# A change to a kernel

A Trainium2 kernel in Tile. Each change is traced through the code before it is run; then its result is given, and at the end why.

## The inputs

From the reference program:

~~~python
D_MODEL = 1024
BATCH = 1
SEQ = 512
DEPTH = 2
DEC_BATCH = 1
DEC_SEQ = 256
PAST_LEN = 128
GRID_W = 64
CHUNK = 128
A_WIDTH = D_MODEL // 2
A_GROUPS = 4
A_GROUP_DIM = A_WIDTH // A_GROUPS
NA_HEADS = 8
NA_HEAD_DIM = (D_MODEL - A_WIDTH) // NA_HEADS
NA_WIDTH = NA_HEADS * NA_HEAD_DIM
NA_KH_MAX = 8
NA_KW = 16
DIFF_HEADS = 8
DIFF_HEAD_DIM = D_MODEL // DIFF_HEADS // 2
DIFF_WIDTH = DIFF_HEADS * 2 * DIFF_HEAD_DIM
D_FF = 4 * D_MODEL
Q_BLOCK = 128
LN_EPS = 1e-5
DEEPNORM_ALPHA = (2 * DEPTH) ** 0.25
DEEPNORM_BETA = (8 * DEPTH) ** -0.25
kernel_name = "hybrid_gmlp_natten_diffattn_encoder"
_first_inputs = setup_inputs
_narrow_inputs = setup_inputs
~~~

The reference program's inputs, by name, type and shape:

~~~text
x_prompt: float32 [1, 512, 1024]
x_sample: float32 [1, 256, 1024]
l0_w_in: float32 [1024, 2560]
l0_w_out: float32 [1024, 1024]
l0_gate_ln_g: float32 [512]
l0_gate_ln_b: float32 [512]
l0_w_spatial: float32 [4, 128, 128]
l0_b_spatial: float32 [4, 128]
l0_na_rpb: float32 [8, 15, 31]
l0_ln1_g: float32 [1024]
l0_ln1_b: float32 [1024]
l0_w_ff1: float32 [1024, 4096]
l0_w_ff2: float32 [4096, 1024]
l0_ln2_g: float32 [1024]
l0_ln2_b: float32 [1024]
l1_w_in: float32 [1024, 3072]
l1_w_out: float32 [1024, 1024]
l1_lambda_q1: float32 [64]
l1_lambda_k1: float32 [64]
l1_lambda_q2: float32 [64]
l1_lambda_k2: float32 [64]
l1_subln_g: float32 [128]
l1_ln1_g: float32 [1024]
l1_ln1_b: float32 [1024]
l1_w_ff1: float32 [1024, 4096]
l1_w_ff2: float32 [4096, 1024]
l1_ln2_g: float32 [1024]
l1_ln2_b: float32 [1024]
~~~

## The kernel

This version passes the check below. Parts that the changes do not touch are left out, as marked.

~~~python
import math
from contextlib import ExitStack
import numpy as np
import concourse.bass as bass
import concourse.tile as tile
from concourse import mybir
from concourse.masks import make_identity
F32 = mybir.dt.float32
F32R = mybir.dt.float32r
AF = mybir.ActivationFunctionType
ALU = mybir.AluOpType
P = 128
D = 1024
NK = 8
NP, NS = 512, 256
NT = NP + NS
TT = NT // P
SPANS = [(0, 384), (384, 768)]
THIRDS = [(0, 256), (256, 512), (512, 768)]
NHEAD = 8
DH = 64
GRID_W = 64
KW = 16
RPB_R, RPB_C = 15, 31
BLK = (16, 32)
ROWS = (8, 4)
ROWLEN = (64, 128)
PAD = (17, 48)
RPB_ROWS = (15, 7)
DFF = 4096
EPS = 1e-5
ALPHA = 4.0 ** 0.25
LAM_INIT = 0.8 - 0.6 * math.exp(-0.3)
BIG = 1e30
HALVES = ((slice(0, DH), slice(DH, P)), (slice(DH, P), slice(0, DH)))
def flat(*lists):
    return [q for l in lists for q in l]
def weave(main, fill, held=0, free=0, lead=1.0, pre=0, ready=lambda fn: True):
    total_m, total_f = sum(c for c, _ in main), sum(c for c, _ in fill)
    done, i = 0.0, 0
    used = 0.0
    while used < pre and i < len(fill):
        used += fill[i][0]
        fill[i][1]()
        i += 1
    for n, (c, fn) in enumerate(main):
        fn()
        done += c
        while i < (len(fill) if n + 1 >= held else min(free, len(fill))) and used * total_m < done * total_f * lead and ready(fill[i][1]):
            used += fill[i][0]
            fill[i][1]()
            i += 1
    for _, fn in fill[i:]:
        fn()
def run(jobs):
    for _, fn in jobs:
        fn()
class Trunk:
    def __init__(self, ctx, tc, a, outs):
        self.ctx, self.tc, self.nc, self.a, self.outs = ctx, tc, tc.nc, a, outs
        nc = self.nc
        keep = ctx.enter_context(tc.tile_pool(name="keep", bufs=1))
        self.keep = keep
        self.psum = ctx.enter_context(
            tc.tile_pool(name="psum", bufs=1, space=bass.MemoryType.PSUM))
        self.small = ctx.enter_context(tc.tile_pool(name="small", bufs=1))
        self.wpool = ctx.enter_context(tc.tile_pool(name="wpool", bufs=1))
        self.xH = keep.tile([P, NK, NT], F32R, name="xh")
        self.xL = keep.tile([P, NK, NT], F32R, name="xl")
        self.nat = [keep.tile([P, D], F32, name=f"nat{t}") for t in range(TT)]
        self.ones = keep.tile([P, P], F32, name="ones")
        nc.vector.memset(self.ones, 1.0 / P)
        self.ident = keep.tile([P, P], F32, name="ident")
        make_identity(nc, self.ident)
        self.eps = keep.tile([P, 1], F32, name="eps")
        nc.vector.memset(self.eps, EPS)
        self.inv = keep.tile([P, 1], F32, name="inv")
        nc.vector.memset(self.inv, -1.0 / D)
        self.half = keep.tile([P, 1], F32, name="half")
# ... lines 80 to 84 left out
        self.hpool = ctx.enter_context(tc.tile_pool(name="hscr", bufs=1, space=bass.MemoryType.DRAM))
        self.edge = ctx.enter_context(tc.tile_pool(name="edge", bufs=1, side="right"))
        self.edge.tile([P, 8], F32, name="edge")
    def uid(self, s):
        self.n += 1
        return f"{s}{self.ph}_{self.n}"
    def bank(self, tag="ps"):
        return self.psum.tile([P, 512], F32, tag=tag, name=self.uid(tag), bufs={"ps": 3, "pa": 5}[tag])
    def warm(self, n):
        ps = self.bank("pa")[:, :P]
        for _ in range(n):
            self.nc.tensor.matmul(ps, self.ones, self.ones, start=True, stop=True)
    def stat(self, w=1):
        return self.small.tile([P, w], F32, tag=f"st{w}", name=self.uid("st"), bufs=20)
    def tok(self, t):
        return slice(t * P, (t + 1) * P)
    def mm3(self, ps, lh, ll, rh, rl, start, stop, more=False):
        kw = dict(skip_group_check=True) if more else {}
        mm = self.nc.tensor.matmul
        mm(ps, lh, rh, start=start, stop=False, **kw)
        mm(ps, lh, rl, start=False, stop=False, **kw)
        mm(ps, ll, rh, start=False, stop=stop, **kw)
    def split(self, src, hi, lo):
        self.nc.scalar.copy(hi, src)
        self.nc.vector.tensor_sub(lo, src, hi.bitcast(F32))
    def weights(self, src, pool=None, spare=False, parts=1, between=None):
        nc = self.nc
        raw = self.wpool.tile([P, D], F32, tag="raw", name=self.uid("raw"), bufs=3)
        if pool is None:
            hi, lo = [self.wpool.tile([P, D], F32R, tag="w", name=self.uid(n), bufs=8) for n in ("wh", "wl")]
        else:
            hi, lo = [pool.tile([P, D], F32R, tag="w2", name=self.uid(n)) for n in ("wh", "wl")]
        for i in range(parts):
            cs = slice(i * D // parts, (i + 1) * D // parts)
            nc.sync.dma_start(raw[:, cs], src[:, cs])
            nc.scalar.copy(hi[:, cs], raw[:, cs])
            (nc.gpsimd if spare else nc.vector).tensor_tensor(lo[:, cs], raw[:, cs], hi[:, cs].bitcast(F32), op=ALU.subtract)
            if between and i == 0:
                between()
        return hi, lo
    def proj_span(self, ws, a, b, evac, step=1):
        box = {}
        def q(k0):
            def f():
                if k0 == 0:
                    box["ps"] = self.bank()[:, :b - a]
                for k in range(k0, k0 + step):
                    wh, wl = [w[:, k * P:(k + 1) * P] for w in ws()]
                    self.mm3(box["ps"], wh, wl, self.xH[:, k, a:b], self.xL[:, k, a:b], k == 0, k == NK - 1)
                if k0 + step == NK:
                    evac(box["ps"], a, b)
            return f
        return [(1.28 * (b - a) * step, q(k)) for k in range(0, NK, step)]
    def row(self, t, vec, n=D):
        self.nc.sync.dma_start(t, bass.AP(tensor=vec.tensor, offset=vec.offset, ap=[[0, P], [1, n]]))
    def col(self, vec, name):
        t = self.keep.tile([P, 1], F32, name=name)
        self.nc.sync.dma_start(t, bass.AP(tensor=vec.tensor, offset=vec.offset, ap=[[1, P], [1, 1]]))
        return t
    def power(self, var, scale=1.0):
        ve, rs = self.stat(), self.stat()
        self.nc.vector.tensor_scalar(ve, var, scale, EPS, op0=ALU.mult, op1=ALU.add)
        self.pow = self.nc.gpsimd.tensor_tensor(rs, ve, self.half, op=ALU.pow)
        return rs
    def gate_norm(self, ps, xs, junk, g, b):
        nc = self.nc
        means, rs = [], []
        for p, x in zip(ps, xs):
            sm = self.stat()
            means.append(self.stat())
            nc.scalar.activation(x, p, AF.Gelu_apprx_tanh, accum_out=sm)
            nc.vector.tensor_scalar(means[-1], sm, -1.0 / 512, None, op0=ALU.mult)
        for x, mean, p in zip(xs, means, ps[:4] + [junk(), junk()]):
            sq = self.stat()
            nc.scalar.activation(p, x, AF.Square, bias=mean, scale=1.0, accum_out=sq)
            rs.append(self.power(sq, 1.0 / 512))
        for x, mean, r in zip(xs, means, rs):
            nc.vector.scalar_tensor_tensor(x, x, mean, g, op0=ALU.add, op1=ALU.mult)
            nc.vector.scalar_tensor_tensor(x, x, r, b, op0=ALU.mult, op1=ALU.add)
            yield
    def norm(self, x, sums, junk, g, b):
        nc = self.nc
        mean, sq = self.stat(), self.stat()
        nc.vector.scalar_tensor_tensor(mean, sums[0], sums[1], self.inv, op0=ALU.add, op1=ALU.mult)
        nc.scalar.activation(junk, x, AF.Square, bias=mean, scale=1.0, accum_out=sq)
        rs = self.power(sq, 1.0 / D)
        nc.vector.scalar_tensor_tensor(x, x, mean, g, op0=ALU.add, op1=ALU.mult)
        nc.vector.scalar_tensor_tensor(x, x, rs, b, op0=ALU.mult, op1=ALU.add)
    def last_norm(self, x, sums, part, g, b, junk, dst):
        nc = self.nc
        first, sq1 = part
# ... lines 176 to 187 left out
        for h in (one, two):
            nc.vector.scalar_tensor_tensor(x[:, h], x[:, h], rs, b[:, h], op0=ALU.mult, op1=ALU.add)
            nc.sync.dma_start(dst[:, h], x[:, h])
    def first_half(self, x, total, junk):
        mean, sq = self.stat(), self.stat()
        self.nc.vector.tensor_scalar(mean, total, -2.0 / D, None, op0=ALU.mult)
        self.nc.scalar.activation(junk[:, :512], x[:, :512], AF.Square, bias=mean, scale=1.0, accum_out=sq)
        return mean, sq
    def turn(self, t):
        nc = self.nc
        cs = self.tok(t)
        def q(i):
            def f():
                ps = self.bank("pa")
                for j in range(4):
                    k = 4 * i + j
                    nc.tensor.transpose(ps[:, j * P:(j + 1) * P], self.nat[t][:, k * P:(k + 1) * P], self.ident)
                self.split(ps.rearrange("p (k c) -> p k c", c=P),
                           self.xH[:, 4 * i:4 * i + 4, cs], self.xL[:, 4 * i:4 * i + 4, cs])
            return f
        return [(440, q(i)) for i in range(2)]
    def nat_group(self, ws, act, t, nh, first, total=None):
        nc = self.nc
        cs = slice(nh * 512, nh * 512 + 512)
        ps = self.bank()
# ... lines 213 to 221 left out
        else:
            nc.vector.scalar_tensor_tensor(x, ps, 1.0, x, op0=ALU.mult, op1=ALU.add, accum_out=total)
    def nat_quanta(self, ws, n, act, first):
        return [(656 * n, lambda t=t, nh=nh: self.nat_group(ws, act, t, nh, first))
                for t in range(TT) for nh in range(2)]
    def nat_last(self, ws, act, gb, junk, lag=2, out=False):
        nc = self.nc
        g, b = gb
# ... lines 230 to 252 left out
    def load_gb(self, pool, tag, g, b):
        out = []
        for v in (g, b):
            out.append(pool.tile([P, D], F32, tag=tag, name=self.uid("gb")))
            self.row(out[-1], v)
        return out
    def after_norm(self, jobs):
        left = TT - len(self.turns)
        for i, (a, b) in enumerate(THIRDS):
            while left < 2 * i + 2:
                run(self.turns.pop(0))
                left += 1
            for ws, spans in jobs:
                run(spans(a, b))
                if self.turns:
                    run(self.turns.pop(0))
                    left += 1
    def lazy(self, fn):
        box = []
        def get():
            if not box:
                box.append(fn())
            return box[0]
        return get
    def softmax_part(self, ps, bneg, pool, width):
        nc = self.nc
        p = pool.tile([P, self.pw], F32, tag="p", name=self.uid("p"))[:, :width]
        mn, sm, r = self.stat(), self.stat(), self.stat()
        nc.vector.tensor_tensor_reduce(out=p, in0=ps, in1=bneg, scale=1.0, scalar=3e38,
                                       op0=ALU.add, op1=ALU.min, accum_out=mn)
        nc.scalar.activation(p, p, AF.Exp, bias=mn, scale=-1.0, accum_out=sm)
        nc.vector.reciprocal(r, sm)
        return p, r, sm
    def keys(self, t):
        if t >= 4:
            return 0, 2, 4
        return (self.first[t], self.count[t], 0) if self.near else (0, 4, 0)
    def attention(self, pl, prob, values, emit):
# ... lines 291 to 294 left out
        def s(t):
            def f():
                p[t] = prob(t)
            return f
        def tr(t):
            def f():
                if "pt" not in box:
                    box["pt"] = [pl.tile([P, offs[-1]], F32R, tag="pt", name=self.uid("pt")) for _ in range(2)]
                    box["st"] = [pl.tile([P, 2, NS], F32R, tag="sp", name=self.uid("sp")) for _ in range(2)]
# ... lines 304 to 341 left out
        S = [(self.cost_s * (self.cost_r if t >= 4 else self.keys(t)[1] / 4) + (self.cost_x if t == 2 else 0), s(t))
             for t in range(TT)]
        T = [(self.cost_t * self.keys(t)[1], tr(t)) for t in range(TT)]
        V = [(1800 if self.near else 2600, pv(True)), (660 if self.near else 990, pv(False))]
        return S, T, V
    @staticmethod
    def runs(steps):
        out, i = [], 0
        while i < len(steps):
            j = i + 1
            while j < len(steps) and (j == i + 1 or steps[j] - steps[j - 1] == steps[i + 1] - steps[i]):
                j += 1
            out.append((i, j))
            i = j
        return out
    def qk_job(self, pool, src, scale, out, spare=False, stack=False):
        nc = self.nc
        ws = self.lazy(lambda: self.weights(src, spare=spare))
        def evac(ps, a, b):
            if "t" not in out:
                out["t"] = pool().tile([P, 2, NT], F32R, tag="h", name=self.uid("qk"))
            hi, lo = out["t"][:, 0, a:b], out["t"][:, 1, a:b]
            if stack:
                assert scale is not None or self.scored >= (3 if a == 0 else 5)
                for n, (own, other) in enumerate(HALVES):
                    hi = out["t"][own, n, a:b]
                    nc.scalar.activation(hi, ps[own], AF.Copy, scale=scale or 1.0)
                    if scale is None:
                        nc.scalar.copy(out["t"][other, n, a:b], ps[own])
                    else:
                        nc.vector.scalar_tensor_tensor(out["t"][other, n, a:b], ps[own], scale, hi.bitcast(F32),
                                                       op0=ALU.mult, op1=ALU.subtract)
                if scale is None:
                    for n, (own, _) in enumerate(HALVES):
                        nc.vector.tensor_sub(self.kl[own, n, a:b], ps[own], out["t"][own, n, a:b].bitcast(F32))
            elif scale is None:
                self.split(ps, hi, lo)
            else:
                nc.scalar.activation(hi, ps, AF.Copy, scale=scale)
                nc.vector.scalar_tensor_tensor(lo, ps, scale, hi.bitcast(F32), op0=ALU.mult, op1=ALU.subtract)
        def quanta(a, b):
            qs = self.proj_span(ws, a, b, evac)
            if stack and scale is None:
                qs[-1][1].after = 3 if a == 0 else 5
            return qs
        return ws, quanta
    def key_lows(self, pool):
        self.scored = TT
        self.kl = pool.tile([P, 2, NT], F32R, tag="kl", name=self.uid("kl"))
        for n, (_, other) in enumerate(HALVES):
            self.nc.gpsimd.memset(self.kl[other, n, :].bitcast(F32), 0.0)
    def v_job(self, pool, src, out, stack=False):
        ws = self.lazy(lambda: [self.weights(src[i]) for i in range(2)])
        def q(t, k0):
            def f():
                cs = self.tok(t)
                if "v" not in out:
                    if stack:
                        v = out["v"] = pool().tile([P, TT, 4, 2 * DH], F32R, tag="v", name=self.uid("v"))
                        out["parts"] = [v[:, :, :, s] for s in (slice(0, DH), slice(DH, 2 * DH))]
                    else:
                        out["v"] = [pool().tile([P, TT, 256], F32R, tag="v", name=self.uid("v")) for _ in range(2)]
# ... lines 404 to 409 left out
                if k0 == 4:
                    if stack:
                        self.split(out["ps"].rearrange("p (h d) -> p h d", d=DH), *[v[:, t] for v in out["parts"]])
                    else:
                        self.split(out["ps"], out["v"][0][:, t, :], out["v"][1][:, t, :])
            return f
        return ws, [(1320, q(t, k0)) for t in range(TT) for k0 in (0, 4)]
    def o_job(self, src, tiles, first):
        ws = self.lazy(lambda: [self.weights(s) for s in src])
        return ws, self.nat_quanta(ws, len(src), self.act_h(tiles), first)
    def act_h(self, tiles):
        return lambda j, t: (tiles()[j][:, 0, self.tok(t)], tiles()[j][:, 1, self.tok(t)])
    def fillers(self, per_unit):
        jobs = [(u, j) for u, js in enumerate(per_unit) for j in js]
        out = [[] for _ in per_unit]
        for i, (u, (ws, quanta)) in enumerate(jobs):
            if i == 0:
                out[u].append((0, ws))
            if i + 1 < len(jobs):
                out[u].append((0, jobs[i + 1][1][0]))
            out[u] += flat(*[quanta(a, b) for a, b in SPANS]) if callable(quanta) else quanta
        return out
    def pipeline(self, mains, fills, wait, lag=2):
        carry = []
        for u, (S, T, V) in enumerate(mains):
            main = S[:lag] + carry
            held = len(main)
            for t in range(lag, TT):
                main += [S[t], T[t - lag]]
            carry = T[TT - lag:] + V
            if u == len(mains) - 1:
                main += [(wait, fn) for _, fn in T[TT - lag:]]
                carry = V
            weave(main, fills[u], held, 12, 1.08 if self.near else 1.04, (1500 if self.near else 3600) if u else 0,
                  lambda fn: self.scored >= getattr(fn, "after", 0))
        run(carry)
    def side(self, name, side, bufs):
        guard = self.tc.tile_pool(name=name, bufs=1, side=side, reuse_waits="tile")
        m = guard.__enter__()
        class Side:
            tags = set(bufs)
            def tile(s, shape, dt, tag, name):
                return m.tile(shape, dt, tag=tag, name=name, bufs=bufs[tag])
            def end(s):
                guard.__exit__(None, None, None)
        return Side()
    @staticmethod
    def both(left, right):
        class Both:
            def tile(s, shape, dt, tag, name):
                return (right if tag in right.tags else left).tile(shape, dt, tag, name)
        return Both()
    def mix0(self, ahead):
        nc, a = self.nc, self.a
        left = self.side("m0l", "left", dict(h=9))
        right = self.side("m0r", "right", dict(v=1, p=4, pt=2, sp=2, tb=1, b=1, mk=1, kl=1))
        pl = self.both(left, right)
        qs, ks, vs = [{} for _ in range(4)], [{} for _ in range(4)], [{} for _ in range(2)]
        aT, bT = [], []
        def qjob(p):
            return self.qk_job(lambda: pl, a["wf0"][4 + p], -0.125, qs[p], stack=True)
        def kjob(p):
            return self.qk_job(lambda: pl, a["wf0"][8 + p], None, ks[p], stack=True)
        def vjob(g):
            return self.v_job(lambda: pl, a["wva0"][g], vs[g], True)
        def ojob(i, n, tiles, first):
            return self.o_job([a["wo0"][i + j] for j in range(n)], tiles, first)
        us = {}
        def ujob(g):
            ws = self.lazy(lambda: self.weights(a["wf0"][g]))
            def evac(ps, c, d):
                u = us[g, c] = pl.tile([P, 512], F32, tag="p", name=self.uid("u"))[:, :d - c]
                self.gelu = nc.scalar.activation(u, ps, AF.Gelu_apprx_tanh)
            return ws, flat(self.proj_span(ws, 0, NP, evac), self.proj_span(ws, NP, NT, evac))
        def mixed(g, sample):
            base, n, nb, w = (NP, 2, 2, 64) if sample else (0, 4, 4, 32)
            if not sample:
                aT.append(pl.tile([P, 2, NT], F32R, tag="h", name=self.uid("aT")))
            at = aT[g]
            cs = slice(base, base + n * P)
            mp = self.bank("pa")[:, :n * P]
            gs = slice((4 * sample + g) * P, (4 * sample + g + 1) * P)
            for j in range(n):
                i = 4 * sample + j
                nc.tensor.matmul(mp[:, j * P:(j + 1) * P], vc[i // 3][:, i % 3, g * P:(g + 1) * P],
                                 wsb[:, gs], start=True, stop=True)
            mx = pl.tile([P, 512], F32, tag="p", name=self.uid("mx"))[:, :n * P]
            bb = bsb[:, gs].rearrange("p (b s) -> p b s", s=w)[:, :, None, :].to_broadcast([P, nb, n, w])
            nc.vector.tensor_add(mx.rearrange("p (b t s) -> p b t s", t=n, s=w),
                                 mp.rearrange("p (t b s) -> p b t s", b=nb, s=w), bb)
            nc.vector.tensor_mul(mx, mx, us[g, base])
            self.split(mx, at[:, 0, cs], at[:, 1, cs])
        per = [[qjob(0), kjob(0)], [ujob(0)], [ujob(1)], [ujob(2)], [ujob(3)]]
        oA = ojob(2, 2, lambda: aT[2:4], False)
        per += [[vjob(0)], [qjob(1), kjob(1)], [ojob(0, 2, lambda: aT[:2], True)], [qjob(2), kjob(2)],
                [vjob(1)], [qjob(3), kjob(3)], [(oA[0], oA[1][:6])], [(oA[0], oA[1][6:])]]
        last = self.lazy(lambda: [self.weights(a["wo0"][4 + j], spare=True) for j in range(4)])
        fills = self.fillers(per)
        self.ph = "V"
        self.near, self.first, self.count, self.pw = True, (0, 0, 1, 2), (2, 3, 3, 2), 512
        self.warm(8)
        vps = [self.bank("pa" if t < 4 else "ps") for t in range(TT)]
        for k in range(NK):
            if k == 3:
                scratch, stores = self.na_rows(pl)
            if k == 6:
                for dst, src in stores:
                    nc.sync.dma_start(dst, src)
            xr = pl.tile([P, NT], F32, tag="h", name=self.uid("xr"))
            def ask():
                for c, d in SPANS if k == 0 else [(0, NT)]:
                    nc.sync.dma_start(xr[:, c:d], a["xt"][k][:, c:d])
                if k == 0:
                    c, d = SPANS[0]
                    self.split(xr[:, c:d], self.xH[:, 0, c:d], self.xL[:, 0, c:d])
# ... lines 525 to 530 left out
            wh, wl = [w[:, (k % 2) * 512:(k % 2) * 512 + 512] for w in ws]
            for t in range(TT):
                cs = self.tok(t)
                self.mm3(vps[t], self.xH[:, k, cs], self.xL[:, k, cs], wh, wl, k == 0, k == NK - 1)
# ... lines 535 to 539 left out
        gates = pl.tile([P, 3, 512], F32, tag="h", name="gates")
        gg, gb = gates[:, 0, :], gates[:, 1, :]
        self.row(gg, a["gate_g"], 512)
        self.row(gb, a["gate_b"], 512)
        wsb, bsb = [pl.tile([P, 1024], F32, tag="pt", name=n) for n in ("wsb", "bsb")]
        nc.sync.dma_start(wsb, a["wsp"])
        self.row(bsb, a["bsp"], 1024)
        for ws, _ in per[3]:
            ws()
        self.na_copies(scratch, 1)
        vg, vc = [[pl.tile([P, 3, 512], F32, tag="h", name=f"{n}{h}") for h in range(2)] for n in ("vg", "vc")]
        gated = self.gate_norm(vps, [vg[i // 3][:, i % 3, :] for i in range(TT)],
                               lambda: pl.tile([P, 512], F32, tag="p", name=self.uid("junk")), gg, gb)
        for i, _ in enumerate(gated):
            base, n, w = (0, 4, 32) if i < 4 else (4, 2, 64)
            j = i - base
            for t in range(base, base + n):
                nc.sync.dma_start(vc[t // 3][j * w:(j + 1) * w, t % 3, :],
                                  vg[i // 3][(t - base) * w:(t - base + 1) * w, i % 3, :])
        for ws, _ in per[4]:
# ... lines 560 to 563 left out
        with self.tc.high_priority(200):
            run(fills[0])
        for g in range(4):
            run(fills[1 + g])
            if g == 3:
                for t in range(TT):
                    nc.sync.dma_start(self.nat[t], a["x"][self.tok(t), :])
            mixed(g, 0)
# ... lines 572 to 575 left out
        with self.tc.issue_after(load.ins):
            self.constants(pl)
        fills[-1].insert(len(fills[-1]) * 2 // 3, (0, last))
        mains = []
        self.pw = 384
        for h in range(8):
            mains.append(self.na_unit(pl, h, qs, ks, vs, bT, tables))
        self.pipeline(mains, fills[5:], 1170)
        right.end()
        ahead()
        self.ph = "O0"
        gb = self.load_gb(pl, "h", a["ln10_g"], a["ln10_b"])
        self.nat_last(last, self.act_h(lambda: bT), gb,
                      lambda: pl.tile([P, D], F32, tag="h", name=self.uid("junk")), 3)
        left.end()
    def na_unit(self, pl, h, qs, ks, vs, bT, tables):
        nc = self.nc
        pr, n = divmod(h, 2)
        rows = slice(n * DH, n * DH + DH)
        box, raws = {}, self.raws
        self.cost_s, self.cost_r, self.cost_x, self.cost_t = 560, 0.62, 600, 122
        def prob(t):
            if t == 0:
                self.ph = f"N{h}"
                box["bn"] = self.na_table(pl, tables, raws[h])
            if t == 3 and h + 1 < NHEAD:
                raws.append(self.na_load(pl, tables, h + 1))
            self.scored = t
            k0, c, base = self.keys(t)
            cs, keys = self.tok(t), slice((base + k0) * P, (base + k0 + c) * P)
            q, k = qs[pr]["t"], ks[pr]["t"]
            s = self.bank("pa")[:, :c * P]
            nc.tensor.matmul(s, q[:, n, cs], k[:, n, keys], start=True, stop=False)
            nc.tensor.matmul(s, q[:, n, cs], self.kl[:, n, keys], start=False, stop=True)
            p, r, _ = self.softmax_part(s, box["bn"][t], pl, c * P)
            nc.scalar.activation(p, p, AF.Copy, scale=r)
            return p
        def values():
            return vs[pr // 2]["v"][:, :, h % 4]
        def emit(o, cs):
            if len(bT) == pr:
                bT.append(pl.tile([P, 2, NT], F32R, tag="h", name=self.uid("bT")))
            x = pl.tile([P, 512], F32, tag="p", name=self.uid("x"))[rows, :cs.stop - cs.start]
            nc.scalar.copy(x, o[HALVES[n][1]])
            nc.vector.tensor_add(x, o[rows], x)
            self.split(x, bT[pr][rows, 0, cs], bT[pr][rows, 1, cs])
        return self.attention(pl, prob, values, emit)
    def na_rows(self, pl):
        nc, a = self.nc, self.a
        dp = self.ctx.enter_context(self.tc.tile_pool(name="scr", bufs=1, space=bass.MemoryType.DRAM))
        scratch, stores = [], []
        for s in range(2):
            w, rows, rl = BLK[s], ROWS[s], ROWLEN[s]
            n = RPB_ROWS[s] * rl
            sm = pl.tile([P, n], F32, tag=("b", "h")[s], name=self.uid("rpb"))[:NHEAD, :]
# ... lines 631 to 635 left out
            base = dp.tile([NHEAD, n], F32, name=f"rpbp{s}")
            stores.append((base, sm))
            step = rows * rl + w
            scratch.append((base, dp.tile([NHEAD, P * step + w], F32, name=f"rpbs{s}"), step))
        return scratch, stores
    def na_masks(self, pl):
        nc, a = self.nc, self.a
        mk = pl.tile([P, 256], F32, tag="mk", name="mk")
        tmp = pl.tile([P, 512], F32, tag="p", name="mtmp")
        cols = self.keep.tile([P, 6], F32, name="cols")
        masks, at = {}, 0
        for s in range(2):
            w, rows, rl = BLK[s], ROWS[s], ROWLEN[s]
            cl, lo, hi = [cols[:, 3 * s + i:3 * s + i + 1] for i in range(3)]
            nc.sync.dma_start(cl, bass.AP(tensor=a["col"].tensor, offset=a["col"].offset + s * P, ap=[[1, P], [1, 1]]))
            nc.vector.tensor_scalar(lo, cl, float(w - 8), None, op0=ALU.add)
            nc.vector.tensor_scalar(hi, cl, float(w + 8), None, op0=ALU.add)
            X = tmp[:, s * 256:s * 256 + 3 * w]
            nc.gpsimd.iota(X, pattern=[[1, 3 * w]], base=0, channel_multiplier=0, allow_small_or_imprecise_dtypes=True)
            edge = tmp[:, s * 256 + 128:s * 256 + 130]
            nc.vector.tensor_scalar(edge[:, 0:1], hi, float(w + 16), None, op0=ALU.max)
            nc.vector.tensor_scalar(edge[:, 1:2], lo, float(16 if s == 0 else 48), None, op0=ALU.min)
            nb = 4 if s == 0 else 2
            kinds = [("first", 0, w, 2 * w, lo, edge[:, 0:1])]
            if s == 0:
                kinds.append(("mid", 1, 0, 3 * w, lo, hi))
            kinds.append(("last", nb - 1, 0, 2 * w, edge[:, 1:2], hi))
            for kind, t, x0, n, l, h in kinds:
                m, v = mk[:, at:at + n], tmp[:, s * 256 + 136:s * 256 + 136 + n]
                at += n
                nc.vector.tensor_scalar(m, X[:, x0:x0 + n], l, BIG, op0=ALU.is_lt, op1=ALU.mult)
                nc.vector.tensor_scalar(v, X[:, x0:x0 + n], h, BIG, op0=ALU.is_ge, op1=ALU.mult)
                nc.vector.tensor_add(m, m, v)
                masks[4 * s + t] = (m, x0, n)
        masks[2] = masks[1]
        return masks
    def na_copies(self, scratch, s):
        w, rows, rl = BLK[s], ROWS[s], ROWLEN[s]
        base, sc, step = scratch[s]
        for r in range(rows):
            self.nc.sync.dma_start(
                bass.AP(tensor=sc.tensor, offset=sc.offset + r * w * step,
                        ap=[[P * step + w, NHEAD], [step + 1, w], [1, rows * rl]]),
                bass.AP(tensor=base.tensor, offset=base.offset + (rows - 1 - r) * rl,
                        ap=[[RPB_ROWS[s] * rl, NHEAD], [0, w], [1, rows * rl]]))
    def na_load(self, pl, tables, h):
        raw = pl.tile([P, 768], F32, tag="tb", name=self.uid("tb"))
        for s in range(2):
            w, rows, rl = BLK[s], ROWS[s], ROWLEN[s]
            _, sc, step = tables[1][s]
            first = h * (P * step + w) + PAD[s] - 1 - (0 if s == 0 else 16)
            self.nc.sync.dma_start(
                raw[:, 384 * s:384 * s + 384].rearrange("p (i x) -> p i x", x=3 * w),
                bass.AP(tensor=sc.tensor, offset=sc.offset + first, ap=[[step, P], [rl, rows], [1, 3 * w]]))
        return raw
    def na_table(self, pl, tables, raw):
        nc = self.nc
        masks = tables[0]
        bn = pl.tile([P, 1408], F32, tag="b", name=self.uid("bn"))
        out, at = [None] * TT, 0
        for s in range(2):
            w, rows = BLK[s], ROWS[s]
            rv = raw[:, 384 * s:384 * s + 384].rearrange("p (i x) -> p i x", x=3 * w)
            for t in ((0, 1, 3) if s == 0 else (4, 5)):
# ... lines 700 to 710 left out
    SEQ = ("P1", "P5", "P6", "P3", "P7", "P2", "P4")
    BANK = {"P1": "a", "P6": "a", "P7": "a", "P4": "a", "P5": "d", "P3": "d", "P2": "b"}
    def fturn(self, t, box):
        nc = self.nc
        cs, c1 = self.tok(t), self.tok(t % 3)
# ... lines 716 to 718 left out
        def move(src, dh, dl):
            ps = self.bank("pa")
            for j in range(4):
                self.nc.tensor.transpose(ps[:, j * P:(j + 1) * P], src[:, j * P:(j + 1) * P], self.ident)
            self.split(ps.rearrange("p (k c) -> p k c", c=P), dh, dl)
        def main(i, src):
            ks = slice(4 * i, 4 * i + 4)
            move(src, self.xH[:, ks, cs], self.xL[:, ks, cs])
        def extra(i, src):
            xh, xl = box["x"]
            move(src, xh[:, i, :, c1], xl[:, i, :, c1])
        def t1():
            d = box[t] = self.wpool.tile([P, D], F32, tag="raw", name=self.uid("td"), bufs=3)
            nc.vector.tensor_sub(d[:, lo], x[:, lo], y[:, lo])
            main(0, d[:, lo])
        def t3():
            d = box[t][:, hi]
            nc.vector.tensor_sub(d, x[:, hi], x[:, lo])
            extra(1, d)
        def t2():
            d = box[t]
            nc.vector.tensor_sub(d[:, lo], x[:, hi], d[:, lo])
            extra(0, d[:, lo])
        def t4():
            d = box[t]
            nc.vector.tensor_sub(d[:, lo], y[:, hi], d[:, lo])
            extra(2, d[:, lo])
# ... lines 746 to 750 left out
    def operand(self, src, pool=None):
        if pool is None:
            w = self.wpool.tile([P, 2, 512], F32R, tag="w", name=self.uid("wh"), bufs=8)
        else:
            w = pool.tile([P, 2, 512], F32R, tag="w2", name=self.uid("wh"))
        self.split(src, w[:, 0, :], w[:, 1, :])
        return w[:, 0, :], w[:, 1, :]
    def ffn(self, layer, ahead=None):
# ... lines 759 to 761 left out
        NPAIR, EARLY, SUPER = 16, 3, [tuple(range(8)), tuple(range(8, 14))]
# ... lines 763 to 767 left out
        for p in range(EARLY):
            raw = self.wpool.tile([P, D], F32, tag="raw", name=self.uid("raw"), bufs=3)
# ... lines 770 to 774 left out
        tile = lambda tag, shape, dt=F32, pool=left: pool.tile(shape, dt, tag=tag, name=self.uid(tag))
        raws, F, hs, right = {}, {}, {}, []
        xh, xl = [tile(n, [P, 3, 4, 384], F32R) for n in ("xh", "xl")]
        box["x"] = xh, xl
        def load(p):
            if p < NPAIR:
                if p > 1:
                    raws[p] = tile("rw", [P, 8, 512])
                nc.sync.dma_start(raws[p][:, 2:6, :].rearrange("p (j h) c -> p j (h c)", j=2),
                                  w1[2 * p:2 * p + 2].rearrange("j p c -> p j c"))
# ... lines 785 to 790 left out
        hd = [self.hpool.tile([len(g), 7, P, 384], F32, name=f"hd{layer}{i}") for i, g in enumerate(SUPER + [(14, 15)])]
        one, two = slice(0, 384), slice(384, 768)
        X = {"P1": (0, one), "P2": (4, one), "P3": (4, two), "P5": (0, two), "P6": 0, "P7": 1, "P4": 2}
# ... lines 794 to 803 left out
        HAVE = {("P1",): 2, ("P5", "P6"): slice(0, 7, 6), ("P3", "P7"): slice(1, 8, 6), ("P2", "P4"): slice(3, 6, 2), ("P4",): 5}
        used, at = [0], [0]
        def summed(p):
            r = raws[p]
            nc.vector.tensor_tensor(r[:, 0], r[:, 4], r[:, 5], op=add)
            nc.vector.tensor_tensor(r[:, 6:8], r[:, 0:4:2], r[:, 2:6:2], op=sub)
            nc.vector.tensor_tensor(r[:, 1], r[:, 3], r[:, 6], op=sub)
        def prepare(upto=len(groups)):
            while at[0] < upto:
# ... lines 813 to 822 left out
                else:
                    h, l = [self.wpool.tile([P, 2, 512], F32R, tag="w", name=self.uid(n), bufs=8) for n in ("wh", "wl")]
# ... lines 825 to 852 left out
        def squared(p, x, src, dst):
            nc.scalar.activation(x, src, AF.Relu)
            nc.scalar.activation(dst, x, AF.Square)
        def first(p):
            f = F[p]
            if p not in hs:
                hs[p] = tile("hs", [P, 8, 384], pool=right[0])
            squared(p, f["t1"], f["t1"], hs[p][:, 0 if p >= 14 else 4])
            if "s1" in f:
                third(p)
        def third(p):
            h = hs[p]
            if p < 14:
                nc.vector.tensor_tensor(h[:, 2:4], h[:, 1:5:3], h[:, 4:8:3], op=sub)
# ... lines 867 to 897 left out
        def store(p):
            s = 0 if p < 8 else 1 if p < 14 else 2
            n = 7 if p < 14 else 4
            nc.sync.dma_start(hd[s][p - (0, 8, 14)[s], :n].rearrange("o p c -> p o c"), hs[p][:, :n])
        turns = self.turns
        self.turns = []
        T = {t: [fn for _, fn in q] for t, q in zip((3, 4, 5), turns)}
# ... lines 905 to 940 left out
    def quarter(self, t, w2, p, i, j):
        first = w2[2 * p + i]
        self.nc.sync.dma_start(t, bass.AP(tensor=first.tensor, offset=first.offset + 512 * j,
                                          ap=[[D, P], [2 * P * D, 2], [1, 512]]))
        return t
    def heads(self, layer, w2):
        self.ph = f"G{layer}0"
        return [self.quarter(self.wpool.tile([P, 2, 512], F32, tag="raw", name=self.uid("raw"), bufs=3), w2, 2 * c, 0, 0)
                for c in range(3)]
    def second(self, layer, left, right, SUPER, hd, w2, ahead, store, heads):
# ... lines 951 to 954 left out
        tile = lambda tag, shape, dt=F32, pool=left: pool.tile(shape, dt, tag=tag, name=self.uid(tag))
        W = [P, 2, 512]
        X = {(0, c): t for c, t in enumerate(heads)}
        Y, Z, V = {}, {}, {}
        SLOT = {"P1": 4, "P5": 1, "P6": 2, "P3": 6, "P7": 3, "P2": 5, "P4": 0}
# ... lines 960 to 962 left out
        def weight(s, n, c):
            p = SUPER[s][2 * c]
            if n == "P1" and (s, c) not in X:
                X[s, c] = self.quarter(tile("gx", W), w2, p, 0, 0)
            elif n == "P5":
                Y[s, c] = self.quarter(tile("gy", W), w2, p, 0, 1)
            elif n == "P6":
                Z[s, c] = self.quarter(tile("gz", W, pool=right), w2, p, 1, 1)
            elif n == "P2":
                V[s, c] = self.quarter(tile("gz", W, pool=right), w2, p, 1, 0)
        def hidden(s, n, c):
            hin[s, n, c] = tile("hi", [P, 2, 384])
            nc.sync.dma_start(hin[s, n, c], hd[s][2 * c:2 * c + 2, SLOT[n]].rearrange("j p c -> p j c"))
        def fetch(i):
            if i < len(units):
                weight(*units[i])
                hidden(*units[i])
        def halves(x):
            q = tile("hq", [P, 2, 768], F32R)
            self.split(x.rearrange("p j c -> p (j c)"), q[:, 0], q[:, 1])
            return q
        def prepare(i):
# ... lines 985 to 1002 left out
            w = [self.wpool.tile(W, F32R, tag="w", name=self.uid(v), bufs=8) for v in ("wh", "wl")]
# ... lines 1004 to 1027 left out
        def heavy(j, pool, tag):
            raw = self.wpool.tile([P, D], F32, tag="raw", name=self.uid("raw"), bufs=3)
            nc.sync.dma_start(raw, w2[28 + j])
            hi, lo = [tile(tag, [P, D], F32R, pool=pool) for _ in range(2)]
            self.split(raw, hi, lo)
            return hi, lo
# ... lines 1034 to 1039 left out
        right = self.side(f"g{layer}r", "right", dict(gz=4, gb=3))
        self.quarter(X[0, 3], w2, SUPER[0][6], 0, 0)
        self.quarter(Y[0, 0], w2, SUPER[0][0], 0, 1)
        LEAD, AHEAD = 3, 6
# ... lines 1044 to 1065 left out
        def act(j, t):
            return [hq[j][:, i, self.tok(t)] for i in range(2)]
        if ahead:
            ahead()
        gb = self.load_gb(right, "gb", a[f"ln2{layer}_g"], a[f"ln2{layer}_b"])
        self.turning = self.turn
        self.nat_last(lambda: ws, act, gb, lambda: right.tile([P, D], F32, tag="gb", name=self.uid("junk")), 2, ahead is None)
# ... lines 1073 to 1075 left out
    def mix1(self, ahead):
# ... lines 1077 to 1080 left out
        def unit(h):
# ... lines 1082 to 1105 left out
            def values():
                return [v[:, :, (h % 2) * P:(h % 2) * P + P] for v in vs[h // 2]["v"]]
            def emit(o, cs):
                if len(aT) == h:
                    aT.append(pl.tile([P, 2, NT], F32R, tag="h", name=self.uid("aT")))
                out = aT[h]
                w = cs.stop - cs.start
                sq = pl.tile([P, 512], F32, tag="p", name=self.uid("sq"))[:, :w]
                nc.scalar.activation(sq, o, AF.Square)
                def rms():
                    ms = self.bank("pa")[:, :w]
                    nc.tensor.matmul(ms, ones, sq, start=True, stop=True)
                    nc.scalar.activation(sq, ms, AF.Ln, bias=self.eps, scale=1.0)
                    nc.scalar.activation(sq, sq, AF.Exp, scale=-0.5)
                    nc.vector.tensor_mul(sq, o, sq)
                    nc.scalar.activation(out[:, 0, cs], sq, AF.Copy, scale=gcol)
                    nc.vector.scalar_tensor_tensor(out[:, 1, cs], sq, gcol, out[:, 0, cs].bitcast(F32),
                                                   op0=ALU.mult, op1=ALU.subtract)
                pend.append(rms)
            return self.attention(pl, prob, values, emit)
        def qjob(h):
            return self.qk_job(lambda: pl, a["wf1"][h], -0.125, qs[h], False, True)
        def kjob(h):
            return self.qk_job(lambda: pl, a["wf1"][8 + h], None, ks[h], False, True)
        def vjob(g):
            return self.v_job(lambda: pl, a["wva1"][g], vs[g])
        def ojob(g):
            return self.o_job([a["wo1"][2 * g + j] for j in range(2)], lambda: aT[2 * g:2 * g + 2], g == 0)
        lead = [qjob(0), kjob(0), qjob(1)]
        per = []
        for h in range(8):
# ... lines 1137 to 1145 left out
            per.append(js)
        fills = self.fillers(per)
        last = self.lazy(lambda: [self.weights(a["wo1"][4 + j]) for j in range(4)])
        fills[-1].insert(len(fills[-1]) * 2 // 3, (0, last))
        self.ph = "D"
        for ws, _ in lead:
            ws()
        yield
        left = self.side("m1l", "left", dict(h=8))
        right = self.side("m1r", "right", dict(v=2, p=7, pt=2, sp=2, tb=1, kl=1))
        pl = self.both(left, right)
        lam, ones, gcol = self.lam, self.ones, self.gcol
        self.near, self.pw = False, 512
        self.key_lows(pl)
        al = pl.tile([P, 1280], F32, tag="tb", name="al")
        parts = [(al[:, :896], 0, [[16, 7], [64, 8], [1, 16]], -48), (al[:, 896:], 1, [[32, 3], [64, 4], [1, 32]], -32)]
        for part, s, pattern, base in parts:
            pos = self.stat()
            nc.sync.dma_start(pos, bass.AP(tensor=a["pos"].tensor, offset=a["pos"].offset + s * P, ap=[[1, P], [1, 1]]))
            nc.vector.tensor_scalar(pos, pos, -1.0, None, op0=ALU.mult)
            nc.gpsimd.iota(part, pattern=pattern, base=base, channel_multiplier=0, allow_small_or_imprecise_dtypes=True)
            nc.scalar.activation(part, part, AF.Abs, bias=pos, scale=1.0)
        self.after_norm(lead)
        self.pipeline([unit(h) for h in range(8)], fills, 2535, 3)
        while pend:
            pend.pop(0)()
        right.end()
        ahead()
        self.ph = "O1"
        gb = self.load_gb(pl, "h", a["ln11_g"], a["ln11_b"])
        self.nat_last(last, self.act_h(lambda: aT[4:]), gb,
                      lambda: pl.tile([P, D], F32, tag="h", name=self.uid("junk")), 3)
        left.end()
        yield
    def constants(self, pl):
        nc, a = self.nc, self.a
        es = []
        for i in (1, 2):
            x, y = [pl.tile([P, 512], F32, tag="p", name=self.uid("lv"))[:, :DH] for _ in range(2)]
            self.row(x, a[f"lq{i}"], DH)
            self.row(y, a[f"lk{i}"], DH)
            nc.vector.tensor_mul(x, x, y)
            s, e = self.stat(), self.stat()
            nc.vector.reduce_sum(s, x, axis=mybir.AxisListType.X)
            nc.scalar.activation(e, s, AF.Exp)
            es.append(e)
        self.lam = self.keep.tile([P, 1], F32, name="lam")
# ... lines 1193 to 1196 left out
def trunk(tc, a, outs):
    with ExitStack() as ctx:
        t = Trunk(ctx, tc, a, outs)
        with tc.manual_schedule(engines={mybir.EngineType.PE, mybir.EngineType.SP}):
            f1 = t.ffn(1)
            m1 = t.mix1(lambda: next(f1))
            f0 = t.ffn(0, lambda: next(m1))
            t.mix0(lambda: next(f0))
            next(f0)
            next(m1)
            next(f1)
def blocks(x, s):
    return np.ascontiguousarray(np.swapaxes(x.reshape(-1, GRID_W // BLK[s], BLK[s], *x.shape[1:]), 0, 1)).reshape(x.shape)
def unblock(x, s):
    return np.swapaxes(x.reshape(GRID_W // BLK[s], -1, BLK[s], *x.shape[1:]), 0, 1).reshape(x.shape)
def host_layout(i):
    c = np.ascontiguousarray
    def ftiles(w):
        k, n = w.shape
        return c(w.reshape(NK, P, n // P, P).transpose(2, 1, 0, 3).reshape(n // P, P, NK * P))
    def vtiles(w):
        n = w.shape[1]
        return c(w.reshape(2, 4, P, n // 256, 256).transpose(3, 0, 2, 1, 4).reshape(n // 256, 2, P, 1024))
    def ktiles(w):
        return c(w.reshape(w.shape[0] // P, P, w.shape[1]))
    i = {k: np.asarray(v) for k, v in i.items()}
    x = np.concatenate([blocks(i[f"x_{n}"][0], s) for s, n in enumerate(("prompt", "sample"))], axis=0)
    ws, bs = [], []
    for s in range(2):
        o = blocks(np.arange(P), s)
        ws.append(i["l0_w_spatial"][:, o][:, :, o].transpose(2, 0, 1).reshape(P, 512))
        bs.append(i["l0_b_spatial"][:, o].reshape(512))
    pos = np.stack([blocks(np.arange(r * GRID_W), s)[:P] for s, r in enumerate(ROWS)]).astype(np.float32)
    w0, w1 = i["l0_w_in"], i["l1_w_in"]
    r = {
# ... lines 1232 to 1253 left out
def kernel(**inputs):
# ... lines 1255 to 1258 left out
    for name, v in host_layout(inputs).items():
        arrays[f"in_{name}_dram"] = v
        args[name] = nc.dram_tensor(f"in_{name}_dram", v.shape, mybir.dt.from_np(v.dtype), kind="ExternalInput").ap()
    outs = [nc.dram_tensor(f"out_{i}_dram", (n, D), F32, kind="ExternalOutput").ap() for i, n in enumerate((NP, NS))]
# ... lines 1263 to 1268 left out
~~~

## The check

Each version is built for the chip and then run in the instruction-level simulator with its race detector on. The run must end, and the outputs must be finite and agree with the reference within bounds. A version can fail by a data race, a semaphore race, a deadlock, NaN or inf, wrong values, a read of memory that it has not written, or a refusal by the build. The simulator fills memory that was never written with NaN and refuses most reads of bytes that still belong to an earlier tile. Tile gives a tile its slot at its first write; tiles of one tag take their slots in the order in which the code first writes them, while other ready work may be reordered; a deadlock over slots is found when the kernel is built.

## Change 1, to the kernel above

~~~diff
--- before.py
+++ after.py
@@ -430,19 +430,19 @@
             out[u] += flat(*[quanta(a, b) for a, b in SPANS]) if callable(quanta) else quanta
         return out
     def pipeline(self, mains, fills, wait, lag=2):
-        carry = []
-        for u, (S, T, V) in enumerate(mains):
-            main = S[:lag] + carry
+        carry, V = [], []
+        for u, (S, T, V1) in enumerate(mains):
+            main = (flat(*zip(S, carry)) if lag > 2 and carry else S[:lag] + carry) + V
+            V = V1
             held = len(main)
             for t in range(lag, TT):
                 main += [S[t], T[t - lag]]
-            carry = T[TT - lag:] + V
+            carry = T[TT - lag:]
             if u == len(mains) - 1:
                 main += [(wait, fn) for _, fn in T[TT - lag:]]
-                carry = V
             weave(main, fills[u], held, 12, 1.08 if self.near else 1.04, (1500 if self.near else 3600) if u else 0,
                   lambda fn: self.scored >= getattr(fn, "after", 0))
-        run(carry)
+        run(V)
     def side(self, name, side, bufs):
         guard = self.tc.tile_pool(name=name, bufs=1, side=side, reuse_waits="tile")
         m = guard.__enter__()
@@ -462,7 +462,7 @@
     def mix0(self, ahead):
         nc, a = self.nc, self.a
         left = self.side("m0l", "left", dict(h=9))
-        right = self.side("m0r", "right", dict(v=1, p=4, pt=2, sp=2, tb=1, b=1, mk=1, kl=1))
+        right = self.side("m0r", "right", dict(v=1, p=4, x=1, pt=2, sp=2, tb=1, b=1, mk=1, kl=1))
         pl = self.both(left, right)
         qs, ks, vs = [{} for _ in range(4)], [{} for _ in range(4)], [{} for _ in range(2)]
         aT, bT = [], []
@@ -475,10 +475,12 @@
         def ojob(i, n, tiles, first):
             return self.o_job([a["wo0"][i + j] for j in range(n)], tiles, first)
         us = {}
+        def narrow():
+            return pl.tile([P, 384], F32, tag="p", name=self.uid("u"))
         def ujob(g):
             ws = self.lazy(lambda: self.weights(a["wf0"][g]))
             def evac(ps, c, d):
-                u = us[g, c] = pl.tile([P, 512], F32, tag="p", name=self.uid("u"))[:, :d - c]
+                u = us[g, c] = (narrow() if c else pl.tile([P, 512], F32, tag="sp", name=self.uid("u")))[:, :d - c]
                 self.gelu = nc.scalar.activation(u, ps, AF.Gelu_apprx_tanh)
             return ws, flat(self.proj_span(ws, 0, NP, evac), self.proj_span(ws, NP, NT, evac))
         def mixed(g, sample):
@@ -493,7 +495,7 @@
                 i = 4 * sample + j
                 nc.tensor.matmul(mp[:, j * P:(j + 1) * P], vc[i // 3][:, i % 3, g * P:(g + 1) * P],
                                  wsb[:, gs], start=True, stop=True)
-            mx = pl.tile([P, 512], F32, tag="p", name=self.uid("mx"))[:, :n * P]
+            mx = (narrow() if sample else pl.tile([P, 512], F32, tag="x", name=self.uid("mx")))[:, :n * P]
             bb = bsb[:, gs].rearrange("p (b s) -> p b s", s=w)[:, :, None, :].to_broadcast([P, nb, n, w])
             nc.vector.tensor_add(mx.rearrange("p (b t s) -> p b t s", t=n, s=w),
                                  mp.rearrange("p (t b s) -> p b t s", b=nb, s=w), bb)
@@ -506,7 +508,7 @@
         last = self.lazy(lambda: [self.weights(a["wo0"][4 + j], spare=True) for j in range(4)])
         fills = self.fillers(per)
         self.ph = "V"
-        self.near, self.first, self.count, self.pw = True, (0, 0, 1, 2), (2, 3, 3, 2), 512
+        self.near, self.first, self.count, self.pw = True, (0, 0, 1, 2), (2, 3, 3, 2), 384
         self.warm(8)
         vps = [self.bank("pa" if t < 4 else "ps") for t in range(TT)]
         for k in range(NK):
@@ -549,7 +551,7 @@
         self.na_copies(scratch, 1)
         vg, vc = [[pl.tile([P, 3, 512], F32, tag="h", name=f"{n}{h}") for h in range(2)] for n in ("vg", "vc")]
         gated = self.gate_norm(vps, [vg[i // 3][:, i % 3, :] for i in range(TT)],
-                               lambda: pl.tile([P, 512], F32, tag="p", name=self.uid("junk")), gg, gb)
+                               lambda: pl.tile([P, 512], F32, tag="sp", name=self.uid("junk")), gg, gb)
         for i, _ in enumerate(gated):
             base, n, w = (0, 4, 32) if i < 4 else (4, 2, 64)
             j = i - base
@@ -580,7 +582,7 @@
         self.pw = 384
         for h in range(8):
             mains.append(self.na_unit(pl, h, qs, ks, vs, bT, tables))
-        self.pipeline(mains, fills[5:], 1170)
+        self.pipeline(mains, fills[5:], 1170, 3)
         right.end()
         ahead()
         self.ph = "O0"
@@ -615,7 +617,7 @@
         def emit(o, cs):
             if len(bT) == pr:
                 bT.append(pl.tile([P, 2, NT], F32R, tag="h", name=self.uid("bT")))
-            x = pl.tile([P, 512], F32, tag="p", name=self.uid("x"))[rows, :cs.stop - cs.start]
+            x = pl.tile([P, 512], F32, tag="x", name=self.uid("x"))[rows, :cs.stop - cs.start]
             nc.scalar.copy(x, o[HALVES[n][1]])
             nc.vector.tensor_add(x, o[rows], x)
             self.split(x, bT[pr][rows, 0, cs], bT[pr][rows, 1, cs])
@@ -641,7 +643,7 @@
     def na_masks(self, pl):
         nc, a = self.nc, self.a
         mk = pl.tile([P, 256], F32, tag="mk", name="mk")
-        tmp = pl.tile([P, 512], F32, tag="p", name="mtmp")
+        tmp = pl.tile([P, 512], F32, tag="x", name="mtmp")
         cols = self.keep.tile([P, 6], F32, name="cols")
         masks, at = {}, 0
         for s in range(2):
@@ -1181,7 +1183,7 @@
         nc, a = self.nc, self.a
         es = []
         for i in (1, 2):
-            x, y = [pl.tile([P, 512], F32, tag="p", name=self.uid("lv"))[:, :DH] for _ in range(2)]
+            x, y = [pl.tile([P, 512], F32, tag="sp", name=self.uid("lv"))[:, :DH] for _ in range(2)]
             self.row(x, a[f"lq{i}"], DH)
             self.row(y, a[f"lk{i}"], DH)
             nc.vector.tensor_mul(x, x, y)
~~~

### Trace

1. The hunks, in order.
   - `pipeline`: the V jobs leave `carry`. With `lag > 2` the carried T jobs are interleaved with S, and V is appended after them. The last act is `run(V)`.
   - `mix0` right pool: new tag `x=1`.
   - `narrow()`: a `[P, 384]` tile of tag p. The `ujob` prompt part moves to tag sp and its sample part to narrow p.
   - `mixed`: the prompt `mx` takes tag x, the sample one narrow p.
   - `pw` is 384 from the start.
   - `gate_norm` junk takes tag sp.
   - The `mix0` pipeline runs with lag 3 instead of 2.
   - `emit` x and `na_masks` tmp take tag x; the `lv` tiles in `constants` take tag sp.

2. New list shape. `carry = T[3:]` holds three jobs, so `flat(*zip(S, carry))` gives S0, T3, S1, T4, S2, T5. V0 and V1 of the previous unit follow, so `held` is 8. Then come S3, T0, S4, T1, S5, T2. For u = 0 the list starts S0, S1, S2 with no V. For u = 7 the three T jobs are appended and `run(V)` closes. No job is lost or doubled. `mix1` already used lag 3, and its V still falls between S2 and S3.

3. Do four p slots bear lag 3? A unit enters with p3, p4 and p5 live. S0 makes four, T3 frees one, S1 makes four, T4 frees one, S2 makes four, T5 leaves three. S3 makes four and T0 frees one. The peak is 4 against `p=4`, and `emit` no longer takes from p. It fits exactly.

4. Tag x, one slot. `mtmp`, each prompt `mx` and each `emit` x are written and last read inside one function body, so no two need to live together. The widest use is 512 columns in a `[P, 512]` tile. This closes.

5. Tag sp, two slots of 2048 bytes (`[P, 2, NS]` F32R is also 2048). Both junk tiles end with their Square. One `us[g, 0]` is live until `mixed(g, 0)`. The x of `lv` ends with `reduce_sum`, its y with the `tensor_mul` before it. The first `st` tiles of the attention are written later in code order. The SP queue waits there only for work traced earlier.

6. Space: p goes from 4 x 2048 = 8192 bytes to 4 x 1536 = 6144, and x adds 2048, giving 8192 again. The printed p tiles of `mix0` are all at most 384 wide now. The growth is zero unless an unprinted p tile is wider.

7. Tags pt and b: T0 of a unit makes the new `pt` pair after V1 of the previous unit. `bn` is rewritten in `prob(0)`, after the previous S5. The kl gate reads `scored`; the pre-run part of u = 1 reaches only q quanta, since 0 + 4 x 491.5 passes 1500. All of these close.

8. Tag v has one slot (`v=1`). `vjob(1)` is `per[9]`, thus the filler of u = 4. Its tile replaces `vs[0]`, which units 0 to 3 read through `vs[pr // 2]["v"]`. V0 and V1 of unit 3 run inside u = 4. So the first split of `vjob(1)` must wait for V1 of unit 3 on PE. How many filler groups does PE meet before V1?

9. Costs for u = 4. S = 280, 420, 1020, 280, 347.2, 347.2, sum 2694.4. T = 244, 366, 366, 244, 244, 244, sum 1708. V = 1800 + 660 = 2460. `total_m` is 6862.4 and `total_f` is 12 x 1320 = 15840. With lead 1.08, a filler runs while `used` is below 2.493 x `done`.

10. The pre-run part, `pre` = 1500: the next `ws` (0), q(0,0) gives 1320, q(0,4) gives 2640. So i = 3, and group 0 awaits its split.

11. Old order, as a control: S0, S1, T4, T5 give done 1188 and target 2962, so q(1,0) runs (3960). V0 gives done 2988 and target about 7449, so q(1,4), q(2,0) and q(2,4) run (7920). V1 follows. Three complete groups, 0 to 2, stood before V1.

12. New order: S0 (target 698), T3 (1306) and S1 (2353) start nothing. T4 gives done 1188 and target 2962: q(1,0), used 3960. S2 gives done 2208 and target about 5504: q(1,4), q(2,0), used 6600. T5 gives target about 6113, nothing. V0 gives done 4252 and target about 10600: q(2,4) 7920, q(3,0) 9240, q(3,4) 10560, q(4,0) 11880. The cap does not stop this. For V0, n + 1 = 7 is below `held` 8, so the limit is 12 list entries; three plus seven is ten. PE therefore meets groups 3 and 4 before V1.

13. Does each group hold a bank? `v_job` keeps `out["ps"]` until the split at `k0 == 4`. Its allocation is in left-out lines (404 to 409), as is the bank of `pv` in `attention`. The other fillers, `proj_span` and `nat_group`, call `self.bank()`, tag ps with 3 banks, while scores, `turn` and `mixed` take "pa". The control in step 11 fits this: three groups exactly fill ps. It also says that V1 then takes its bank elsewhere, or the passing code would stop.

14. Followed through: groups 0, 1 and 2 fill the three ps banks. Their splits go into the new v tile, whose slot belongs to `vs[0]` until V1 of unit 3 has read it. q(3,0) needs a ps bank and stands before V1 on PE. PE is under `manual_schedule`, so V1 cannot pass it. The Trainium skill's tensor engine page likewise says that only LDWEIGHTS is pulled ahead, while matmuls stay in program order. q(3,0) waits for the split of group 0, that split for V1, and V1 for q(3,0).

15. Could the other units do this? In u = 1, 3 and 5 the fillers write tag h with 9 slots. The peaks are at most 9 (qs, ks, four aT, bT, new qs, new ks in u = 1), so no slot there depends on a later V. `mix1` has `v=2`. Only u = 4 closes a cycle.

16. Weighing: slots p, x, sp and the byte sum close. The cycle among tag v, tag ps and PE order in u = 4 follows from printed costs and does not depend on timing. It rests on `v_job` drawing from the three ps banks, which its `out["ps"]` and sibling fillers suggest. The forecast is a deadlock over slots, found when the kernel is built.

Verdict before the run: it deadlocks (chance of passing: 20 in 100).

### Result

The version deadlocked.

~~~text
DeadlockException: Deadlock detected!
Tile vN3_375_2059 (needed by I-2085, InstTensorCopy from kernel.py::108) is waiting for a slot of tag 'v' of pool 'm0r' (bufs=1); all of that tag's slots are held by vN0_147_1022.
Tile bnN5_432_2376 (needed by I-2377, InstTensorTensor from kernel.py::706) is waiting for a slot of tag 'b' of pool 'm0r' (bufs=1); all of that tag's slots are held by bnN4_377_2087.
Tile tbN5_465_2535 (needed by I-2536, InstDMACopy from kernel.py::689) is waiting for a slot of tag 'tb' of pool 'm0r' (bufs=1); all of that tag's slots are held by tbN4_404_2273.
Tile whN5_459_2502 (needed by I-2505, InstTensorCopy from kernel.py::120) is waiting for a slot of tag 'w' of pool 'wpool' (bufs=8); all of that tag's slots are held by whN3_341_1922, whN3_344_1928, whN3_373_2054, whN4_429_2358, wlN3_342_1923, wlN3_345_1929, wlN3_374_2055, wlN4_430_2359.
Tile psN4_400_2209 (needed by I-2210, InstMatmult from kernel.py::104) is waiting for a slot of tag 'ps' of pool 'psum' (bufs=3); all of that tag's slots are held by psN3_376_2060, psN4_390_2125, psN4_396_2163.
If the tiles on a line above must be live at the same time, raise bufs= for their tag or give some of them another tag.
  line 1265, in kernel: with tile.TileContext(nc) as tc:
~~~

## Trying a fix

Step 14 found this cycle: `vN3_375_2059` waits for `vN0_147_1022`, while `psN3_376_2060`, `psN4_390_2125` and `psN4_396_2163` match groups 0 to 2, and `psN4_400_2209` matches q(3,0). A repair must hold q(3,0) behind V1; the `after` gate already supplies the means.

~~~diff
--- before.py
+++ after.py
@@ -506,4 +506,5 @@
         per += [[vjob(0)], [qjob(1), kjob(1)], [ojob(0, 2, lambda: aT[:2], True)], [qjob(2), kjob(2)],
                 [vjob(1)], [qjob(3), kjob(3)], [(oA[0], oA[1][:6])], [(oA[0], oA[1][6:])]]
+        per[9][0][1][6][1].after = 3
         last = self.lazy(lambda: [self.weights(a["wo0"][4 + j], spare=True) for j in range(4)])
         fills = self.fillers(per)
~~~

Entry 6 of `vjob(1)` is q(3,0). Its `after = 3` holds it until S3 sets `scored` to 3, and V1 precedes S3. Three groups then stand before V1, as in the passing order, and their splits can follow V1. Unit 4 reads the new v tile only in u = 5. In u = 5 tag h needs exactly nine slots. The remaining risk is a fault in units 4 to 7 that this deadlock hid. Chance of passing: 80 in 100.

The patched version passed the check.

The run confirms that the cycle is gone and that no second fault in units 4 to 7 stops the check; it was not run on a chip. The patch cures the fault in `vjob(1)` alone. It gives up the fillers from `q(3,0)` on between V0 and S3, slightly later than V1 requires. Holding `q(3,0)` back is not the only way to break the cycle, as the try had it: `v=2` in the right pool would break the cycle too, since the split of group 0 then need not wait for V1. It takes 12288 more bytes per partition, whose room is not printed, and it was not run.

## Why change 1 failed

The rule comes from the code and the message: a filler that needs a fourth `ps` bank may not stand on PE before V1 while three groups hold theirs until V1 frees tag `v`. Before the change, S2 stood after V1, and T3 of unit 3 stood in unit 3's own list, so `used` stopped at 7920 before V1, with group 2 complete. The cap of 12 entries gave no protection.

On a chip. The build stops while the instructions are being ordered, so no program exists and nothing reaches a chip.

The trace in hindsight. The forecast was right, by the right cause. Step 12 decided it, and with `total_m` 6862.4 and the factor 2.493 it holds, as does the control of step 11.

Steps 13 and 14 rested on left-out lines for where `out["ps"]` is allocated and which bank V1 takes. The three `ps` holders, the first named right after `vN3_375`, support the first point; the bank of V1 stays unprinted.

Step 15 names `v=2` as what protects `mix1`, but without `stack` one `v_job` takes both slots for its pair of tiles. What keeps `mix1` as it was is that its lag was already 3 and the same jobs precede V0 in both orders.

The patched version keeps every hunk of the change and the limit of 12. Its run bears out, taken together, the closings on `p`, `x`, `sp` and space in steps 3 to 6, and the conclusion of step 15 for the other units.

To carry over. When a change moves consumers later in a woven issue order, recount how many filler groups now precede the last reader of a tag whose slots are all held, and compare that with the PSUM banks the unsplit groups hold on an engine kept in program order.
